# Two-layer modulated transformer trunk with feed-forwards and three-branch token mixing

A Trainium2 kernel in Tile, and a series of changes to it. Each change is traced through the code, then its result is given.

For each of two layers, `trunk` runs `ffn`, `mixing` and `ffn` again over 256 tokens held as two 128-row tiles `x_t`, with `pre` and `post` applying RMS normalisation, modulation and the gated residual. Weights stream from DRAM through three `raw` slots and most are split by ScalarE and VectorE into F32R `hi` and `lo` halves, so that `mm3` builds near-fp32 products from three TensorE matmuls in PSUM. `mixing` joins a gated MLP branch, an attention branch with compressed keys and two causal parts, and a short convolution branch. The generators `mod_cols` and `mod_gate` compute modulation vectors in small steps between the other work. Temporaries share slots by tag, chiefly `s4` (4 KiB), `s2` (2 KiB) and `yt` (4 KiB), and Tile orders all engines by data dependencies and slot releases.

## The inputs

The reference program's inputs, by name, type and shape:

~~~text
x: float32 [1, 256, 1024]
c: float32 [1, 1024]
mod_w: float32 [2, 1024, 9216]
mod_b: float32 [2, 9216]
norm_g: float32 [2, 6, 1024]
ffn_w13: float32 [2, 2, 1024, 5632]
ffn_w2: float32 [2, 2, 2816, 1024]
w_in: float32 [2, 1024, 3864]
gm_ln_g: float32 [2, 512]
gm_ln_b: float32 [2, 512]
gm_ws: float32 [2, 4, 128, 128]
gm_bs: float32 [2, 4, 128]
cmp_pe: float32 [2, 2, 32, 64]
cmp_w1: float32 [2, 2, 2048, 128]
cmp_w2: float32 [2, 2, 128, 64]
conv_w: float32 [2, 3, 512]
w_branch: float32 [2, 3, 512, 1024]
w_gate: float32 [2, 1024, 3072]
w_out: float32 [2, 1024, 1024]
~~~

## The kernel

This version passes the check below.

~~~python
from collections import deque
from contextlib import ExitStack
import concourse.bass as bass
import concourse.tile as tile
from concourse import mybir
from concourse._compat import with_exitstack
from concourse.masks import make_identity
F32 = mybir.dt.float32
F32R = mybir.dt.float32r
BF16 = mybir.dt.bfloat16
AF = mybir.ActivationFunctionType
ALU = mybir.AluOpType
AX = mybir.AxisListType
PSUM = bass.MemoryType.PSUM
L = 2
S = 256
D = 1024
FF = 2816
P = 128
NT = 2
NCH = FF // 256
EPS = 1e-6
NEG = -1e30
GELU_C = 0.035677408136300125
GELU_K = 22.363860002236387
RAW_BUFS = 3
UNIT_BUFS = 8
HOLD_CH = 4
S4 = 9
S2 = 6
N_PAIRS = L * (2 * 33 + 40 + 36)
def consts():
    import numpy as np
    o = {}
    pos = np.arange(S, dtype=np.float32)
    inv = (1.0 / (500000.0 ** (np.arange(0, 16, 2, dtype=np.float32) / 16.0))).astype(np.float32)
    ang = (pos[:, None] * inv[None, :]).astype(np.float32)
    cos, sin = np.cos(ang).astype(np.float32), np.sin(ang).astype(np.float32)
    cos16 = np.concatenate([cos, cos], 1).reshape(NT, P, 16).transpose(1, 0, 2)
    sin16 = np.concatenate([sin, sin], 1).reshape(NT, P, 16).transpose(1, 0, 2)
    q = np.arange(P)
    diag = np.where(q[None, :] <= q[:, None], 0.0, NEG).astype(np.float32)
    t = np.arange(S).reshape(NT, P).T
    end = np.arange(15) * 16 + 31
    ok = end[None, None, :] <= t[:, :, None]
    cbias = np.where(ok, 0.0, NEG).astype(np.float32)
    cone = ok.astype(np.float32)
    o["rope"] = np.concatenate([cos16.reshape(P, 32), sin16.reshape(P, 32)], 1)
    o["mask"] = np.concatenate([diag, cbias.reshape(P, 30), cone.reshape(P, 30)], 1)
    return o
@with_exitstack
def trunk(ctx: ExitStack, tc: tile.TileContext, order, x_in, c_in, wst, smalls, gmws, ng_rows, modb, lnrows, rope_c, mask_c, out):
    nc = tc.nc
    E = ctx.enter_context
    cp = E(tc.tile_pool(name="cp", bufs=1))
    rawp = E(tc.tile_pool(name="rawp", bufs=RAW_BUFS))
    wp = E(tc.tile_pool(name="wp", bufs=UNIT_BUFS))
    sp = E(tc.tile_pool(name="sp", bufs=1))
    ps_y = E(tc.tile_pool(name="ps_y", bufs=2, space=PSUM))
    ps_m = E(tc.tile_pool(name="ps_m", bufs=2, space=PSUM))
    ps_t = E(tc.tile_pool(name="ps_t", bufs=2, space=PSUM))
    V, A, G, T = nc.vector, nc.scalar, nc.gpsimd, nc.tensor
    def s4(name, shape=(P, NT, 512), dt=F32):
        return sp.tile(list(shape), dt, name=name, tag="s4", bufs=S4)
    def s2(name, shape=(P, NT, 256), dt=F32):
        return sp.tile(list(shape), dt, name=name, tag="s2", bufs=S2)
    def yt_tile(name, shape, dt=F32R):
        return sp.tile(list(shape), dt, name=name, tag="yt", bufs=6)
    def sm(name, shape, bufs=4):
        return sp.tile(list(shape), F32, name=name, tag=name, bufs=bufs)
    def y_tile(name):
        return ps_y.tile([P, 2, 512], F32, name=name, tag="y")
    def m_tile(name):
        return ps_m.tile([P, 512], F32, name=name, tag="m")
    def t_tile(name):
        return ps_t.tile([P, 512], F32, name=name, tag="t")
    sizes = [("cT", 8), ("ngT", L * 3 * 8), ("mbT", L * 6 * 8), ("conv", L * 12), ("pe", L * 32), ("bs", L * 4), ("cw2", L * 256)]
    tot = sum(n for _, n in sizes)
    sml = cp.tile([P, tot], F32, name="sml")
    nc.sync.dma_start(sml, smalls)
    view, at = {}, 0
    for n, w in sizes:
        view[n] = sml[:, at : at + w]
        at += w
    x_t = [cp.tile([P, D], F32, name=f"x{t}") for t in range(NT)]
    rope = cp.tile([P, 2, NT, 16], F32, name="rope")
    mask = cp.tile([P, 188], F32, name="mask")
    ident = cp.tile([P, P], F32, name="ident")
    make_identity(nc, ident)
    ones_r = cp.tile([P, P], F32R, name="ones_r")
    G.memset(ones_r.bitcast(F32), 1.0)
    mhalf = cp.tile([P, 16], F32, name="mhalf")
    G.memset(mhalf, -0.5)
    kcB = cp.tile([P, 2, 30], F32, name="kcB")
    G.memset(kcB, 0.0)
    cact = cp.tile([P, 8], F32, name="cact")
    cth = cp.tile([P, 8], F32, name="cth")
    A.activation(cth, view["cT"], AF.Tanh, scale=0.5)
    V.scalar_tensor_tensor(out=cact, in0=cth, scalar=1.0, in1=view["cT"], op0=ALU.add, op1=ALU.mult)
    V.tensor_scalar(cact, cact, 0.5, None, op0=ALU.mult)
    crow = cp.tile([P, D], F32, name="crow")
    cro2 = s4("cro2", (P, D))
    nc.sync.dma_start(cro2, bass.AP(tensor=c_in.tensor, offset=c_in.offset, ap=[[0, P], [1, D]]))
    A.activation(crow, cro2, AF.Tanh, scale=0.5)
    V.scalar_tensor_tensor(out=crow, in0=crow, scalar=1.0, in1=cro2, op0=ALU.add, op1=ALU.mult)
    V.tensor_scalar(crow, crow, 0.5, None, op0=ALU.mult)
    def load(desc, cols=2048):
        i = len(order)
        order.append(desc)
        raw = rawp.tile([P, 2048], F32, name="raw", tag="raw")
        nc.sync.dma_start(raw[:, :cols], wst[i, :, :cols])
        return raw
    def units(desc, width=1024):
        raw = load(desc, 2 * width)
        res = []
        for u in range(2):
            hi = wp.tile([P, 1024], F32R, name="hi", tag="hi")
            lo = wp.tile([P, 1024], F32R, name="lo", tag="lo")
            src = raw[:, u * width : (u + 1) * width]
            A.activation(hi[:, :width], src, AF.Copy)
            V.tensor_tensor(lo[:, :width], src, hi[:, :width].bitcast(F32), ALU.subtract)
            res.append((hi, lo))
        return res
    def mm3(o, xh, xl, wh, wl, start, stop):
        T.matmul(o, lhsT=xh, rhs=wh, start=start, stop=False)
        T.matmul(o, lhsT=xh, rhs=wl, start=False, stop=False)
        T.matmul(o, lhsT=xl, rhs=wh, start=False, stop=stop)
    def rows(ap2, n):
        return bass.AP(tensor=ap2.tensor, offset=ap2.offset, ap=[[0, P], [1, n]])
    mods = {}
    def mod_cols(l, i):
        raw_c = cp.tile([P, 8, 2], F32, name="mraw", tag="mraw", bufs=2)
        o = cp.tile([P, 8, 2], F32, name="mcol", tag="mcol", bufs=2)
        mods[(l, i)] = o
        mb = view["mbT"][:, (l * 3 + i) * 16 : (l * 3 + i + 1) * 16].rearrange("p (j k) -> p k j", j=2)
        for k in range(8):
            raw = load(("modT", l, i, k))
            for j in range(2):
                V.scalar_tensor_tensor(out=raw[:, j * D : (j + 1) * D], in0=raw[:, j * D : (j + 1) * D], scalar=1.0, in1=crow, op0=ALU.mult, op1=ALU.mult, accum_out=raw_c[:, k, j : j + 1])
            if l == 0 and i == 0:
                V.tensor_tensor(o[:, k], raw_c[:, k], mb[:, k], ALU.add)
                V.scalar_tensor_tensor(out=o[:, k, 1:2], in0=o[:, k, 1:2], scalar=1.0, in1=view["ngT"][:, k : k + 1], op0=ALU.add, op1=ALU.mult)
            if k < 7:
                yield
        if not (l == 0 and i == 0):
            V.tensor_tensor(o, raw_c, mb, ALU.add)
            V.scalar_tensor_tensor(out=o[:, :, 1], in0=o[:, :, 1], scalar=1.0, in1=view["ngT"][:, (l * 3 + i) * 8 : (l * 3 + i + 1) * 8], op0=ALU.add, op1=ALU.mult)
        yield
    def mod_gate(l, i):
        acc = cp.tile([P, D], F32, name="acc", tag="acc", bufs=1)
        G.memset(acc, 0.0)
        G.dma_start(acc[0:1, :], modb[l, 3 * i + 2])
        for h in range(4):
            raw = load(("mod", l, 3 * i + 2, h))
            for u in range(2):
                k = 2 * h + u
                V.scalar_tensor_tensor(out=acc, in0=raw[:, u * D : (u + 1) * D], scalar=cact[:, k : k + 1], in1=acc, op0=ALU.mult, op1=ALU.add)
            if h < 3:
                yield
        o = cp.tile([P, D], F32, name="gate", tag="gate", bufs=1)
        nc.sync.dma_start(o, rows(ng_rows[l, i], D))
        ah, al = s4("ah", (P, D), F32R), s4("al", (P, D), F32R)
        A.activation(ah, acc, AF.Copy)
        V.tensor_tensor(al, acc, ah.bitcast(F32), ALU.subtract)
        for h in range(2):
            pt = t_tile("modg")
            hs = slice(h * 512, (h + 1) * 512)
            T.matmul(pt, lhsT=ones_r, rhs=ah[:, hs], start=True, stop=False)
            T.matmul(pt, lhsT=ones_r, rhs=al[:, hs], start=False, stop=True)
            V.scalar_tensor_tensor(out=o[:, hs], in0=pt, scalar=1.0 if i == 1 else 0.5, in1=o[:, hs], op0=ALU.mult, op1=ALU.mult)
        mods[(l, i, "g")] = o
        yield
    jobs = deque()
    def mod_step(n=1):
        for _ in range(n):
            while jobs:
                try:
                    next(jobs[0])
                    break
                except StopIteration:
                    jobs.popleft()
    def mod_all():
        while jobs:
            mod_step()
    def rstd(name, ss, n):
        v = sm(name + "v", [P, 1])
        V.tensor_scalar(v, ss, 1.0 / n, EPS, op0=ALU.mult, op1=ALU.add)
        r = sm(name + "r", [P, 1])
        G.tensor_tensor(r, v, mhalf[:, 0:1], ALU.pow)
        return r
    def junk():
        return cp.tile([P, D], BF16, name="junk", tag="junk", bufs=1)
    def post(t, y, g):
        yf = y.rearrange("p a b -> p (a b)")
        ss = sm("ssy", [P, 1])
        A.activation(junk(), yf, AF.Square, accum_out=ss)
        u = s4("u", (P, D))
        V.tensor_tensor(u, yf, g, ALU.mult)
        r = rstd("ry", ss, D)
        V.scalar_tensor_tensor(out=x_t[t], in0=u, scalar=r, in1=x_t[t], op0=ALU.mult, op1=ALU.add)
    def pre(t, hT, mc):
        ss = sm("ssx", [P, 1])
        A.activation(junk(), x_t[t], AF.Square, accum_out=ss)
        r = rstd("rx", ss, D)
        xn = s4("xn", (P, D))
        V.tensor_scalar(xn, x_t[t], r, None, op0=ALU.mult)
        h32 = s4("h32", (P, 8, P))
        for hh in range(2):
            pt = t_tile("xT")
            for i in range(4):
                k = 4 * hh + i
                T.transpose(out=pt[:, i * P : (i + 1) * P], in_=xn[:, k * P : (k + 1) * P], identity=ident)
            for i in range(4):
                k = 4 * hh + i
                if hh == 0:
                    V.tensor_scalar(h32[:, k], pt[:, i * P : (i + 1) * P], mc[:, k, 1:2], mc[:, k, 0:1], op0=ALU.mult, op1=ALU.add)
                else:
                    A.activation(h32[:, k], pt[:, i * P : (i + 1) * P], AF.Identity, scale=mc[:, k, 1:2], bias=mc[:, k, 0:1])
            ks = slice(4 * hh, 4 * hh + 4)
            ts = slice(t * P, (t + 1) * P)
            A.activation(hT[0][:, ks, ts], h32[:, ks], AF.Copy)
            V.tensor_tensor(hT[1][:, ks, ts], h32[:, ks], hT[0][:, ks, ts].bitcast(F32), ALU.subtract)
    def hT_tiles():
        return [cp.tile([P, 8, S], F32R, name=f"hT{i}", tag=f"hT{i}", bufs=1) for i in range(2)]
    def proj(o, t, hT, us, width, kpu=2):
        n = len(us) * kpu
        for k in range(n):
            hi, lo = us[k // kpu]
            c = (k % kpu) * width
            ts = slice(t * P, (t + 1) * P)
            mm3(o, hT[0][:, k, ts], hT[1][:, k, ts], hi[:, c : c + width], lo[:, c : c + width], k == 0, k == n - 1)
    def ffn(l, f, hT, nxt):
        hid = {}
        def chunk_units(j):
            return units(("w13", l, f, j, 0)) + units(("w13", l, f, j, 1))
        def chunk_t(j, t, us, st):
            pm = m_tile("gu")
            proj(pm, t, hT, us, 512)
            if t == 0:
                st["h"] = s2("ht")
            h = st["h"][:, t]
            A.activation(h, pm[:, :256], AF.Tanh, scale=0.5)
            V.scalar_tensor_tensor(out=h, in0=h, scalar=1.0, in1=pm[:, :256], op0=ALU.add, op1=ALU.mult)
            V.tensor_tensor(h, h, pm[:, 256:], ALU.mult)
        def chunk_end(j, st):
            pt = t_tile("hT")
            for t in range(NT):
                for k in range(2):
                    T.transpose(out=pt[:, k * S + t * P : k * S + (t + 1) * P], in_=st["h"][:, t, k * P : (k + 1) * P], identity=ident)
            o = yt_tile("hid", (P, 2, 512))
            A.activation(o[:, 0], pt, AF.Copy, scale=0.5)
            V.scalar_tensor_tensor(out=o[:, 1], in0=pt, scalar=0.5, in1=o[:, 0].bitcast(F32), op0=ALU.mult, op1=ALU.subtract)
            hid[j] = o
        y = [None, None]
        def down_t(j, t, us):
            if j == 0:
                y[t] = y_tile("yf")
            for k in range(2):
                kt = 2 * j + k
                hi, lo = us[k]
                c = slice(k * S + t * P, k * S + (t + 1) * P)
                for n in range(2):
                    ns = slice(n * 512, (n + 1) * 512)
                    mm3(y[t][:, n], hid[j][:, 0, c], hid[j][:, 1, c], hi[:, ns], lo[:, ns], kt == 0, kt == 2 * NCH - 1)
        st = [{}, {}]
        us = [chunk_units(0), chunk_units(1)]
        for t in range(NT):
            for j in range(2):
                chunk_t(j, t, us[j], st[j])
                if t == 1:
                    chunk_end(j, st[j])
        mod_step(2)
        first_held = NCH - HOLD_CH
        for j in range(2, NCH):
            if j - 2 < first_held:
                w = units(("w2", l, f, j - 2))
                for t in range(NT):
                    down_t(j - 2, t, w)
            uu, sj = chunk_units(j), {}
            for t in range(NT):
                chunk_t(j, t, uu, sj)
            chunk_end(j, sj)
            mod_step(2 if j < 4 else 1)
        for j in range(NCH - 2, first_held):
            w = units(("w2", l, f, j))
            for t in range(NT):
                down_t(j, t, w)
        mod_all()
        held = {j: units(("w2", l, f, j)) for j in range(first_held, NCH)}
        hT2 = None
        g = mods[(l, 2 * f, "g")]
        for t in range(NT):
            for j in range(first_held, NCH):
                down_t(j, t, held[j])
            post(t, y[t], g)
            if nxt is not None:
                if t == 0:
                    hT2 = hT_tiles()
                pre(t, hT2, mods[nxt])
            else:
                nc.sync.dma_start(out[0, t * P : (t + 1) * P, :], x_t[t])
        return hT2
    def transposed(src, name):
        for h in range(2):
            pt = t_tile(name)
            for i in range(2):
                for t in range(NT):
                    T.transpose(out=pt[:, i * S + t * P : i * S + (t + 1) * P], in_=src[:, t, (2 * h + i) * P : (2 * h + i + 1) * P], identity=ident)
            yield h, pt.rearrange("p (a b) -> p a b", a=2)
    def mixing(l, hT, nxt):
        def in_units(lo_c, n):
            return units(("in", l, ((lo_c, n),), 0)) + units(("in", l, ((lo_c, n),), 1))
        def chunk(us, name, width=512):
            o = y_tile(name)
            for t in range(NT):
                proj(o[:, t, :width], t, hT, us, width)
            return o
        C0 = 1024 + 512 + 768 + 24
        u_cg, u_xt = in_units(C0 + 512, 512), in_units(C0 + 1024, 512)
        p_cg, p_xt = None, None
        for t in range(NT):
            if t == 0:
                p_cg = y_tile("cg")
            proj(p_cg[:, t], t, hT, u_cg, 512)
            if t == 0:
                p_xt = y_tile("xt")
            proj(p_xt[:, t], t, hT, u_xt, 512)
        h2 = s4("h2")
        A.activation(h2, p_cg, AF.Copy)
        V.tensor_tensor(h2, h2, p_xt, ALU.mult)
        mod_step(1)
        p_bg = chunk(in_units(C0, 512), "bg")
        h2T = s4("h2T", (P, 4, S))
        for h, pt in transposed(h2, "h2t"):
            A.activation(h2T[:, 2 * h : 2 * h + 2], pt, AF.Copy)
        cv = s4("cv", (P, 4, S))
        for k in range(4):
            w = [view["conv"][:, (l * 4 + k) * 3 + i : (l * 4 + k) * 3 + i + 1] for i in range(3)]
            V.tensor_scalar(cv[:, k], h2T[:, k], w[2], None, op0=ALU.mult)
            V.scalar_tensor_tensor(out=cv[:, k, 1:], in0=h2T[:, k, : S - 1], scalar=w[1], in1=cv[:, k, 1:], op0=ALU.mult, op1=ALU.add)
            V.scalar_tensor_tensor(out=cv[:, k, 2:], in0=h2T[:, k, : S - 2], scalar=w[0], in1=cv[:, k, 2:], op0=ALU.mult, op1=ALU.add)
        bg = s4("bg")
        A.activation(bg, p_bg, AF.Copy)
        yT = {}
        yT[2] = [yt_tile("yTc", (P, 4, S)) for _ in range(2)]
        for h, pt in transposed(bg, "bgt"):
            hs = slice(2 * h, 2 * h + 2)
            V.tensor_tensor(cv[:, hs], cv[:, hs], pt, ALU.mult)
            A.activation(yT[2][0][:, hs], cv[:, hs], AF.Copy)
            V.tensor_tensor(yT[2][1][:, hs], cv[:, hs], yT[2][0][:, hs].bitcast(F32), ALU.subtract)
        mod_step(1)
        ws = s2("ws", (P, 4, P))
        nc.sync.dma_start(ws, gmws[l])
        G.affine_select(out=ws, in_=ws, pattern=[[0, 4], [1, P]], compare_op=ALU.is_ge, fill=0.0, base=0, channel_multiplier=-1)
        wsh, wsl = s2("wsh", (P, 4, P), F32R), s2("wsl", (P, 4, P), F32R)
        A.activation(wsh, ws, AF.Copy)
        V.tensor_tensor(wsl, ws, wsh.bitcast(F32), ALU.subtract)
        ln = s4("ln", (P, 2, 512))
        nc.sync.dma_start(ln.rearrange("p a b -> p (a b)"), rows(lnrows[l], 1024))
        def gelu2(o, xx, p):
            A.activation(p, xx, AF.Square)
            V.scalar_tensor_tensor(out=p, in0=p, scalar=GELU_K, in1=xx, op0=ALU.add, op1=ALU.mult)
            A.activation(p, p, AF.Tanh, scale=GELU_C)
            V.scalar_tensor_tensor(out=o, in0=p, scalar=1.0, in1=xx, op0=ALU.add, op1=ALU.mult)
        p_v = chunk(in_units(512, 512), "v")
        v2 = s4("v2")
        gelu2(v2, p_v, v2)
        st = sm("bst", [P, NT, 6], bufs=1)
        mv = sm("mv", [P, NT, 2], bufs=1)
        for t in range(NT):
            V.bn_stats(out=st[:, t], in_=v2[:, t])
            V.bn_aggr(out=mv[:, t], in_=st[:, t])
        vv = sm("lnv", [P, NT], bufs=1)
        V.tensor_scalar(vv, mv[:, :, 1], 0.25, EPS, op0=ALU.mult, op1=ALU.add)
        vr = sm("lnr", [P, NT], bufs=1)
        G.tensor_tensor(vr, vv, mhalf[:, 0:2], ALU.pow)
        V.tensor_scalar(vr, vr, 0.5, None, op0=ALU.mult)
        for t in range(NT):
            V.tensor_scalar(v2[:, t], v2[:, t], mv[:, t, 0:1], vr[:, t : t + 1], op0=ALU.subtract, op1=ALU.mult)
        V.tensor_tensor(v2, v2, ln[:, 0:1].to_broadcast([P, NT, 512]), ALU.mult)
        V.tensor_tensor(v2, v2, ln[:, 1:2].to_broadcast([P, NT, 512]), ALU.add)
        vh, vl = s4("vh", dt=F32R), s4("vl", dt=F32R)
        A.activation(vh, v2, AF.Copy)
        V.tensor_tensor(vl, v2, vh.bitcast(F32), ALU.subtract)
        mod_step(1)
        p_u = chunk(in_units(0, 512), "u")
        u2, gp = s4("u2"), s4("gp")
        gelu2(u2, p_u, gp)
        mod_step(1)
        p_q = chunk(in_units(1024, 512), "q")
        qraw = s4("qraw")
        A.activation(qraw, p_q, AF.Copy)
        qrot = s4("qrot", (P, NT, 8, 64))
        V.tensor_copy(qrot.rearrange("p t h d -> p t (h d)"), qraw)
        p_sv = y_tile("sv")
        sv = p_sv.rearrange("p a (b n c) -> p (a b) n c", b=2, n=2)
        for g in range(4):
            gs = slice(g * P, (g + 1) * P)
            mm3(sv[:, g], wsh[:, g], wsl[:, g], vh[:, :, gs], vl[:, :, gs], True, True)
        ya = s4("ya")
        for g in range(4):
            gs = slice(g * P, (g + 1) * P)
            V.scalar_tensor_tensor(out=ya[:, :, gs], in0=sv[:, g], scalar=view["bs"][:, l * 4 + g : l * 4 + g + 1], in1=u2[:, :, gs], op0=ALU.add, op1=ALU.mult)
        yT[0] = [yt_tile("yTa", (P, 4, S)) for _ in range(2)]
        for h, pt in transposed(ya, "yat"):
            hs = slice(2 * h, 2 * h + 2)
            A.activation(yT[0][0][:, hs], pt, AF.Copy, scale=0.5)
            V.scalar_tensor_tensor(out=yT[0][1][:, hs], in0=pt, scalar=0.5, in1=yT[0][0][:, hs].bitcast(F32), op0=ALU.mult, op1=ALU.subtract)
        mod_step(1)
        KV = 1024 + 512
        kv = [(KV + 128 * i, 128) for i in range(6)]
        cA = (kv[2], kv[4], kv[0], (KV + 768, 24))
        cB = (kv[1], kv[3], kv[5])
        uA = units(("in", l, cA, 0), 816) + units(("in", l, cA, 1), 816)
        p_a = chunk(uA, "kva", 408)
        krot = s4("krot", (P, NT, 4, 2, 64))
        kvc = s4("kvc", (P, NT, 4, 2, 64))
        for t in range(NT):
            for i in range(2):
                A.activation(krot[:, t, :, i], p_a[:, t, 0:256].rearrange("p (b d) -> p b d", d=64), AF.Copy)
                A.activation(kvc[:, t, 0:2, i], p_a[:, t, 256:384].rearrange("p (b d) -> p b d", d=64), AF.Copy)
        sg = sm("sg", [P, NT, 8, 3], bufs=1)
        A.activation(sg.rearrange("p t h b -> p t (h b)"), p_a[:, :, 384:408], AF.Tanh, scale=0.5)
        V.tensor_scalar(sg, sg, 0.5, 0.5, op0=ALU.mult, op1=ALU.add)
        uB = units(("in", l, cB, 0), 768) + units(("in", l, cB, 1), 768)
        p_b = chunk(uB, "kvb", 384)
        vd = s4("vd", (P, NT, 4, 2, 64))
        for t in range(NT):
            src = p_b[:, t, 128:384].rearrange("p (b d) -> p b d", d=64)
            for i in range(2):
                A.activation(vd[:, t, :, i], src, AF.Copy)
                A.activation(kvc[:, t, 2:4, i], p_b[:, t, 0:128].rearrange("p (b d) -> p b d", d=64), AF.Copy)
        mod_step(1)
        nh = 8
        for buf in (krot.rearrange("p t h i d -> p t (h i) d"), qrot):
            mc, ms = s2("mc", (P, NT, nh, 16)), s2("ms", (P, NT, nh, 16))
            cs = [rope[:, i].unsqueeze(2).to_broadcast([P, NT, nh, 16]) for i in range(2)]
            V.tensor_tensor(mc, buf[:, :, :, 0:16], cs[0], ALU.mult)
            V.tensor_tensor(ms, buf[:, :, :, 0:16], cs[1], ALU.mult)
            V.tensor_tensor(buf[:, :, :, 0:8], mc[:, :, :, 0:8], ms[:, :, :, 8:16], ALU.subtract)
            V.tensor_tensor(buf[:, :, :, 8:16], mc[:, :, :, 8:16], ms[:, :, :, 0:8], ALU.add)
        qT, qrT, kT = s4("qT", (P, 4, S)), s4("qrT", (P, 4, S)), s4("kT", (P, 4, S))
        for src, dst in ((qraw, qT), (qrot.rearrange("p t h d -> p t (h d)"), qrT)):
            for h, pt in transposed(src, "qt"):
                A.activation(dst[:, 2 * h : 2 * h + 2], pt, AF.Copy)
        kc2 = s4("kc2", (P, 4, S))
        for src, dst in ((kvc, kc2), (krot, kT)):
            for h in range(2):
                pt = t_tile("kt")
                p3 = pt.rearrange("p (a b) -> p a b", a=2)
                for i in range(2):
                    for t in range(NT):
                        T.transpose(out=p3[:, i, t * P : (t + 1) * P], in_=src[:, t, 2 * h + i].rearrange("p a d -> p (a d)"), identity=ident)
                hs = slice(2 * h, 2 * h + 2)
                if dst is kT:
                    A.activation(dst[:, hs], p3, AF.Copy)
                else:
                    A.activation(dst[0:64, hs], p3[0:64], AF.Copy)
                    A.activation(dst[64:128, hs, 0 : S - 1], p3[64:128, :, 1:S], AF.Copy)
        vcd = sm("vcd", [15, 2, P], bufs=1)
        for kind in range(2):
            w1 = load(("cw1", l, kind))
            blk = s2("blk", (P, 16, 2, 15))
            src = kc2[:, 2 * kind]
            src = bass.AP(tensor=src.tensor, offset=src.offset, ap=[src.ap[0], [2, 16], [S, 2], [16, 15]])
            pe = view["pe"][:, (l * 2 + kind) * 16 : (l * 2 + kind + 1) * 16]
            pe = pe.unsqueeze(2).unsqueeze(3).to_broadcast([P, 16, 2, 15])
            V.tensor_tensor(blk, src, pe, ALU.add)
            ph = m_tile("ph")
            for k in range(16):
                T.matmul(ph[:, :30], lhsT=w1[:, k * P : (k + 1) * P], rhs=blk[:, k].rearrange("p g n -> p (g n)"), start=k == 0, stop=k == 15)
            gg, g2 = sm("cgp", [P, 30], bufs=2), sm("cg2", [P, 30], bufs=2)
            gelu2(g2, ph[:, :30], gg)
            w2 = view["cw2"][:, (l * 2 + kind) * P : (l * 2 + kind + 1) * P]
            po = t_tile("po")
            if kind == 0:
                T.matmul(po[:, :30], lhsT=w2, rhs=g2, start=True, stop=True)
                for i in range(2):
                    rs = slice(64 * i, 64 * i + 64)
                    A.activation(kcB[rs, :, 15 * i : 15 * i + 15], po[rs, :30].rearrange("p (g n) -> p g n", g=2), AF.Copy, scale=0.5)
            else:
                for g in range(2):
                    T.matmul(po[0:15, g * P : (g + 1) * P], lhsT=g2[:, g * 15 : (g + 1) * 15], rhs=w2, start=True, stop=True)
                A.activation(vcd.rearrange("p g d -> p (g d)"), po[0:15, :256], AF.Copy, scale=0.5)
        pcv = m_tile("pc")[:, :240].rearrange("p (t h n) -> p t h n", t=NT, h=8)
        for t in range(NT):
            for hp in range(4):
                T.matmul(pcv[:, t, 2 * hp : 2 * hp + 2].rearrange("p h n -> p (h n)"), lhsT=qT[:, hp, t * P : (t + 1) * P], rhs=kcB[:, hp // 2], start=True, stop=True)
        pc = sm("pcs", [P, NT, 8, 15], bufs=1)
        cbias = mask[:, 128:158].rearrange("p (t n) -> p t n", t=NT)
        cone = mask[:, 158:188].rearrange("p (t n) -> p t n", t=NT)
        for t in range(NT):
            V.scalar_tensor_tensor(out=pc[:, t], in0=pcv[:, t], scalar=0.125, in1=cbias[:, t : t + 1].to_broadcast([P, 8, 15]), op0=ALU.mult, op1=ALU.add)
        cmx = sm("cmx", [P, NT, 8], bufs=1)
        V.tensor_reduce(cmx, pc, axis=AX.X, op=ALU.max)
        V.tensor_tensor(pc, pc, cmx.unsqueeze(3).to_broadcast([P, NT, 8, 15]), ALU.subtract)
        A.activation(pc, pc, AF.Exp)
        csum = sm("csum", [P, NT, 8], bufs=1)
        V.tensor_reduce(csum, pc, axis=AX.X, op=ALU.add)
        V.tensor_tensor(pc, pc, cone.unsqueeze(2).to_broadcast([P, NT, 8, 15]), ALU.mult)
        V.reciprocal(csum, csum)
        V.tensor_tensor(csum, csum, sg[:, :, :, 0], ALU.mult)
        V.tensor_tensor(pc, pc, csum.unsqueeze(3).to_broadcast([P, NT, 8, 15]), ALU.mult)
        yT[1] = [yt_tile("yTb", (P, 4, S)) for _ in range(2)]
        for t in range(NT):
            nk = (t + 1) * P
            for g in range(2):
                pT = {}
                for br in range(2):
                    for kt in range(t + 1):
                        pT[br, kt] = s2("pT", (P, 4, P))
                pcT = s2("pcT", (P, 4, P))
                prob = []
                for hl in range(4):
                    h = 4 * g + hl
                    rs = slice(64 * (h % 2), 64 * (h % 2) + 64)
                    sc = m_tile("sc").rearrange("p (b n) -> p b n", b=2)
                    for br in range(2):
                        T.matmul(sc[:, br, :nk], lhsT=qrT[rs, h // 2, t * P : (t + 1) * P], rhs=kT[rs, 2 * br + g, :nk], start=True, stop=True)
                    dg = sc[:, :, t * P : nk]
                    V.tensor_tensor(dg, dg, mask[:, 0:128].unsqueeze(1).to_broadcast([P, 2, P]), ALU.add)
                    mx, nsum = sm("mx", [P, 2]), sm("nsum", [P, 2])
                    V.tensor_reduce(mx, sc[:, :, :nk], axis=AX.X, op=ALU.max)
                    V.tensor_scalar(mx, mx, -0.125, None, op0=ALU.mult)
                    pr = s2("pr")
                    for br in range(2):
                        A.activation(pr[:, br, :nk], sc[:, br, :nk], AF.Exp, scale=0.125, bias=mx[:, br : br + 1], accum_out=nsum[:, br : br + 1])
                    V.reciprocal(nsum, nsum)
                    V.tensor_tensor(nsum, nsum, sg[:, t, h, 1:3], ALU.mult)
                    for br in range(2):
                        V.tensor_scalar(pr[:, br, :nk], pr[:, br, :nk], nsum[:, br : br + 1], None, op0=ALU.mult)
                    prob.append(pr)
                    tp = t_tile("pt")
                    n = 0
                    for br in range(2):
                        for kt in range(t + 1):
                            T.transpose(out=tp[:, n * P : (n + 1) * P], in_=pr[:, br, kt * P : (kt + 1) * P], identity=ident)
                            n += 1
                    n = 0
                    for br in range(2):
                        for kt in range(t + 1):
                            A.activation(pT[br, kt][:, hl], tp[:, n * P : (n + 1) * P], AF.Copy)
                            n += 1
                tp = t_tile("pct")
                for hl in range(4):
                    T.transpose(out=tp[0:15, hl * P : (hl + 1) * P], in_=pc[:, t, 4 * g + hl], identity=ident)
                A.activation(pcT[0:15].rearrange("p h q -> p (h q)"), tp[0:15], AF.Copy)
                po = m_tile("pv")
                T.matmul(po, lhsT=vcd[:, g], rhs=pcT[0:15].rearrange("p h q -> p (h q)"), start=True, stop=False)
                for br in range(2):
                    for kt in range(t + 1):
                        T.matmul(po, lhsT=vd[:, kt, 2 * br + g].rearrange("p a d -> p (a d)"), rhs=pT[br, kt].rearrange("p h q -> p (h q)"), start=False, stop=br == 1 and kt == t)
                pv = po.rearrange("p (a b q) -> p a b q", a=2, b=2)
                ts = slice(t * P, (t + 1) * P)
                for i in range(2):
                    rs = slice(64 * i, 64 * i + 64)
                    hs = slice(2 * g, 2 * g + 2)
                    A.activation(yT[1][0][rs, hs, ts], pv[rs, :, i], AF.Copy)
                    V.tensor_tensor(yT[1][1][rs, hs, ts], pv[rs, :, i], yT[1][0][rs, hs, ts].bitcast(F32), ALU.subtract)
        merged = [None, None]
        def gate(b, n):
            p = chunk(units(("gate", l, b, n, 0)) + units(("gate", l, b, n, 1)), "gt")
            th = s4("th")
            A.activation(th, p, AF.Tanh, scale=0.5)
            return th
        def branch(b, n, th, first):
            us = units(("br", l, b, n))
            p = y_tile("br")
            for t in range(NT):
                proj(p[:, t], t, yT[b], us, 512)
            V.scalar_tensor_tensor(out=th, in0=th, scalar=1.0, in1=p, op0=ALU.add, op1=ALU.mult)
            if first:
                merged[n] = th
            else:
                V.tensor_tensor(merged[n], merged[n], th, ALU.add)
        for b in (0, 2):
            for n in range(2):
                th = gate(b, n)
                branch(b, n, th, b == 0)
                mod_step(1)
        ths = [gate(1, 0), gate(1, 1)]
        mod_step(2)
        mT = hT_tiles()
        for n in range(2):
            branch(1, n, ths[n], False)
            for h, pt in transposed(merged[n], "mt"):
                hs = slice(4 * n + 2 * h, 4 * n + 2 * h + 2)
                A.activation(mT[0][:, hs], pt, AF.Copy, scale=0.5)
                V.scalar_tensor_tensor(out=mT[1][:, hs], in0=pt, scalar=0.5, in1=mT[0][:, hs].bitcast(F32), op0=ALU.mult, op1=ALU.subtract)
        mod_all()
        wo = []
        for h in range(4):
            wo += units(("out", l, h))
        g = mods[(l, 1, "g")]
        hT2 = None
        for t in range(NT):
            y = y_tile("yo")
            ts = slice(t * P, (t + 1) * P)
            for k in range(8):
                for n in range(2):
                    ns = slice(n * 512, (n + 1) * 512)
                    mm3(y[:, n], mT[0][:, k, ts], mT[1][:, k, ts], wo[k][0][:, ns], wo[k][1][:, ns], k == 0, k == 7)
            post(t, y, g)
            if t == 0:
                hT2 = hT_tiles()
            pre(t, hT2, mods[nxt])
        return hT2
    jobs.append(mod_cols(0, 0))
    mod_all()
    for t in range(NT):
        nc.sync.dma_start(x_t[t], x_in[0, t * P : (t + 1) * P, :])
    nc.sync.dma_start(rope.rearrange("p a t d -> p (a t d)"), rope_c)
    nc.sync.dma_start(mask, mask_c)
    hT = hT_tiles()
    for t in range(NT):
        pre(t, hT, mods[(0, 0)])
    for l in range(L):
        jobs.extend([mod_gate(l, 0), mod_cols(l, 1)])
        hT = ffn(l, 0, hT, (l, 1))
        jobs.extend([mod_gate(l, 1), mod_cols(l, 2)])
        hT = mixing(l, hT, (l, 2))
        jobs.append(mod_gate(l, 2))
        if l + 1 < L:
            jobs.append(mod_cols(l + 1, 0))
        hT = ffn(l, 1, hT, (l + 1, 0) if l + 1 < L else None)
def pack(inp, order):
    import numpy as np
    st = np.zeros((N_PAIRS, P, 2048), np.float32)
    def put(i, blocks):
        at = 0
        for b in blocks:
            st[i, :, at : at + b.shape[1]] = b
            at += b.shape[1]
    def kt(w, k):
        return w[k * P : (k + 1) * P]
    for i, d in enumerate(order):
        kind, l = d[0], d[1]
        if kind == "w13":
            w, j = inp["ffn_w13"][l, d[2]], d[3]
            cols = [(256 * j, 256), (FF + 256 * j, 256)]
            put(i, [kt(w, k)[:, c : c + n] for k in range(4 * d[4], 4 * d[4] + 4) for c, n in cols])
        elif kind == "w2":
            put(i, [kt(inp["ffn_w2"][l, d[2]], 2 * d[3] + k) for k in range(2)])
        elif kind == "in":
            w = inp["w_in"][l]
            put(i, [kt(w, k)[:, c : c + n] for k in range(4 * d[3], 4 * d[3] + 4) for c, n in d[2]])
        elif kind == "gate":
            w, c = inp["w_gate"][l], D * d[2] + 512 * d[3]
            put(i, [kt(w, k)[:, c : c + 512] for k in range(4 * d[4], 4 * d[4] + 4)])
        elif kind == "br":
            put(i, [kt(inp["w_branch"][l, d[2]], k)[:, 512 * d[3] : 512 * d[3] + 512] for k in range(4)])
        elif kind == "out":
            put(i, [kt(inp["w_out"][l], 2 * d[2] + k) for k in range(2)])
        elif kind == "cw1":
            put(i, [kt(inp["cmp_w1"][l, d[2]], k) for k in range(16)])
        elif kind == "mod":
            put(i, [kt(inp["mod_w"][l], 2 * d[3] + k)[:, D * d[2] : D * d[2] + D] for k in range(2)])
        else:
            w = inp["mod_w"][l]
            put(i, [w[:, D * (3 * d[2] + j) + P * d[3] : D * (3 * d[2] + j) + P * d[3] + P].T for j in range(2)])
    return st
def kernel(**inputs):
    import numpy as np
    import concourse.bacc as _bacc
    from concourse.bass_utils import run_bass_kernel_spmd as _run
    inp = {k: np.ascontiguousarray(v) for k, v in inputs.items()}
    arrays = {"x_dram": inp["x"], "c_dram": inp["c"]}
    ng = inp["norm_g"]
    smalls = [
        inp["c"].reshape(8, P).T,
        ng[:, 0::2].reshape(L * 3, 8, P).transpose(2, 0, 1).reshape(P, -1),
        inp["mod_b"].reshape(L, 3, 3, 8, P)[:, :, :2].transpose(4, 0, 1, 2, 3).reshape(P, -1),
        inp["conv_w"].reshape(L, 3, 4, P).transpose(3, 0, 2, 1).reshape(P, -1),
        inp["cmp_pe"].reshape(L, 2, 16, P).transpose(3, 0, 1, 2).reshape(P, -1),
        inp["gm_bs"].transpose(2, 0, 1).reshape(P, -1),
        np.concatenate([inp["cmp_w2"]] * 2, 3).transpose(2, 0, 1, 3).reshape(P, -1),
    ]
    arrays["smalls_dram"] = np.concatenate(smalls, 1)
    arrays["gmws_dram"] = np.ascontiguousarray(inp["gm_ws"].transpose(0, 3, 1, 2))
    arrays["ng_dram"] = np.ascontiguousarray(ng[:, 1::2])
    arrays["modb_dram"] = inp["mod_b"].reshape(L, 9, 1, D)
    arrays["ln_dram"] = np.concatenate([inp["gm_ln_g"], inp["gm_ln_b"]], 1)
    cst = consts()
    arrays["rope_dram"] = cst["rope"]
    arrays["mask_dram"] = cst["mask"]
    nc = _bacc.Bacc("TRN2", target_bir_lowering=False, num_devices=1)
    aps = {k: nc.dram_tensor(k, a.shape, F32, kind="ExternalInput").ap() for k, a in arrays.items()}
    wst = nc.dram_tensor("w_dram", (N_PAIRS, P, 2048), F32, kind="ExternalInput").ap()
    out = nc.dram_tensor("out_0_dram", (1, S, D), F32, kind="ExternalOutput").ap()
    order = []
    with tile.TileContext(nc) as tc:
        trunk(tc, order, aps["x_dram"], aps["c_dram"], wst, aps["smalls_dram"], aps["gmws_dram"], aps["ng_dram"], aps["modb_dram"], aps["ln_dram"], aps["rope_dram"], aps["mask_dram"], out)
    assert len(order) == N_PAIRS
    arrays["w_dram"] = pack(inp, order)
    r = _run(nc, [arrays], core_ids=[0])
    return r.results[0]["out_0_dram"]
~~~

## The check

Each version is built for the chip and then run in the instruction-level simulator with its race detector on. The run must end, and the outputs must be finite and agree with the reference within bounds. A version can fail by a data race (a PSUM bank conflict among them), a semaphore race, a deadlock, NaN or inf, wrong values, a read of memory that it has not written, or a refusal by the build. The simulator fills memory that was never written with NaN and refuses most reads of bytes that still belong to an earlier tile. Tile gives a tile its slot at its first write; tiles of one tag take their slots in the order in which the code first writes them, while other ready work may be reordered; a deadlock over slots is found when the kernel is built.

## Change 1, to the kernel above

~~~diff
--- before.py
+++ after.py
@@ -61,9 +61,9 @@
     ps_t = E(tc.tile_pool(name="ps_t", bufs=2, space=PSUM))
     V, A, G, T = nc.vector, nc.scalar, nc.gpsimd, nc.tensor
     def s4(name, shape=(P, NT, 512), dt=F32):
-        return sp.tile(list(shape), dt, name=name, tag="s4", bufs=S4)
+        return sp.tile(list(shape), dt, name=name, tag="s4", bufs=9)
     def s2(name, shape=(P, NT, 256), dt=F32):
-        return sp.tile(list(shape), dt, name=name, tag="s2", bufs=S2)
+        return sp.tile(list(shape), dt, name=name, tag="s2", bufs=8)
     def yt_tile(name, shape, dt=F32R):
         return sp.tile(list(shape), dt, name=name, tag="yt", bufs=6)
     def sm(name, shape, bufs=4):
~~~

The change writes the slot counts of `s4` and `s2` as literals, keeping nine for `s4` and giving `s2` eight in place of six. Two things are to be checked: whether the two further `s2` slots fit in a partition beside `cp`, `rawp`, `wp` and the rest of `sp`, and whether the `pT`, `pcT` and `pr` tiles of the attention loop obtain slots without a cyclic wait.

Before `sp` is placed, `rawp` holds 3 × 8 = 24 KiB per partition and `wp` holds 2 tags × 8 × 4 = 64 KiB. `cp` holds about 43.6 KiB: `hT0` and `hT1` 16, `x0` and `x1` 8, `crow`, `acc` and `gate` 12, `junk` 2, `sml` about 3, and small tiles about 2.6. The Trainium skill, page "SBUF — State Buffer", puts the usable part of a partition at about 208 KiB, so about 76.4 KiB remain.

In `sp`, `s4` takes 9 × 4 = 36 KiB, `s2` now 8 × 2 = 16 and `yt` 6 × 4 = 24, together 76 KiB. The `sm` tiles come on top: `vcd` alone reserves 1 KiB on every partition and `pcs` nearly another, with almost 4 KiB in all. The demand is nearly 80 KiB, so the pool `sp` does not fit.

The attention loop would find its slots: at `t` = 1 four `pT` tiles stay with one `pr`, then with `pcT`, five of eight. The build refuses the pool whatever that order is.

Verdict: the build refuses it.

Result: the version was refused by the build.

~~~text
ValueError: Not enough space for pool "sp" with 79.90625 kb per partition, max_allocated=0 in MemoryType.SB. There was 76.25 kb per partition left
  Pool allocated at kernel.py:58
  line 692, in kernel: trunk(tc, order, aps["x_dram"], aps["c_dram"], wst, aps["smalls_dram"], aps["gmws_dram"], aps["ng_dram"], aps["modb_dram"], aps["ln_dram"], aps["rope_dram"], aps["mask_dram"], out)
~~~

## Change 2, to the kernel above

~~~diff
--- before.py
+++ after.py
@@ -136,7 +136,7 @@
         for k in range(8):
             raw = load(("modT", l, i, k))
             for j in range(2):
-                V.scalar_tensor_tensor(out=raw[:, j * D : (j + 1) * D], in0=raw[:, j * D : (j + 1) * D], scalar=1.0, in1=crow, op0=ALU.mult, op1=ALU.mult, accum_out=raw_c[:, k, j : j + 1])
+                V.scalar_tensor_tensor(out=junk(), in0=raw[:, j * D : (j + 1) * D], scalar=1.0, in1=crow, op0=ALU.mult, op1=ALU.mult, accum_out=raw_c[:, k, j : j + 1])
             if l == 0 and i == 0:
                 V.tensor_tensor(o[:, k], raw_c[:, k], mb[:, k], ALU.add)
                 V.scalar_tensor_tensor(out=o[:, k, 1:2], in0=o[:, k, 1:2], scalar=1.0, in1=view["ngT"][:, k : k + 1], op0=ALU.add, op1=ALU.mult)
~~~

The change sends the elementwise output of the `mod_cols` products to a BF16 `junk()` tile instead of back into `raw`, keeping `accum_out` into `raw_c`. Two things are to be checked: whether `raw_c` receives sums of fp32 products independent of the BF16 output dtype, and whether the single `junk` slot passes between these tiles and those of `pre` and `post` without a race or cyclic wait.

Each `scalar_tensor_tensor` multiplies 1024 F32 elements of `raw` by `crow`. It has two results: the element stream, now sent to `junk()`, and `accum_out`, one column of the F32 tile `raw_c`. The Trainium skill, page "VectorE: DVE Perf Modes", states that the engine computes in fp32 and that the accumulator is written out by its own read instruction. BF16 therefore narrows only the stream, which no line reads, and `raw_c` gets the sum of fp32 products.

`junk` is `[P, D]`, so the stream writes 1024 elements, as many as it reads, into the slot that already exists. Every `junk` tile has a single accessor, the instruction that writes it. Its slot is released when that instruction completes, and Tile makes the next writer, on VectorE or ScalarE, wait for this.

A writer's operands, `raw`, `crow`, `x_t[t]` or `yf`, come from earlier lines, and each `raw` is fully read before the code's next `load`. Each of these waits points backward in the code, so the `junk` slot closes no circle.

Verdict: it passes the check.

Result: the version passed the check.

## Change 3, to the kernel above

~~~diff
--- before.py
+++ after.py
@@ -65,7 +65,7 @@
     def s2(name, shape=(P, NT, 256), dt=F32):
         return sp.tile(list(shape), dt, name=name, tag="s2", bufs=S2)
     def yt_tile(name, shape, dt=F32R):
-        return sp.tile(list(shape), dt, name=name, tag="yt", bufs=6)
+        return sp.tile(list(shape), dt, name=name, tag="s4", bufs=S4)
     def sm(name, shape, bufs=4):
         return sp.tile(list(shape), F32, name=name, tag=name, bufs=bufs)
     def y_tile(name):
~~~

The change moves the tiles of `yt_tile` from their own six-slot tag `yt` to the tag `s4`, whose slot count stays `S4`. Two things are to be checked: whether nine slots cover the `yT` pairs and every other `s4` tile live with them in `mixing`, in first-write order, and whether the `hid` tiles of `ffn` leave slots for `ah`, `al`, `u`, `xn` and `h32`.

`yTc`, `yTa`, `yTb` and `hid` have 1024 four-byte elements each, one `s4` slot. When `vd` is first written, `yTc` (2), `yTa` (2), `qraw`, `qrot`, `krot` and `kvc` are held: nine with `vd`. `qT` is the tenth and takes the slot of `qraw`. The last readers of `qraw`, the transposes of `h` = 1, write the second `ps_t` slot and need nothing from `qT`, so they run first and free it. `qrT`, `kc2` and `kT` likewise follow `qrot`, `kvc` and `krot`, since the preceding copies have emptied `ps_t`. After `kc2` and `qT` end, seven remain, and the `yTb` pair makes nine. `gate` then reaches eight: six `yT` tiles and two `th`.

In `ffn`, `first_held` is 7, so `hid[7]` to `hid[10]` stay to the end; `u`, `xn` and `h32` make seven. `ah` and `al` come after `chunk_end` of chunk 2, beside `hid[1]` and `hid[2]`. In `mixing` they come at the fourth `mod_step`, beside `yTc` (2), `vh`, `vl` and `u2`: seven. Nine slots suffice throughout.

Verdict: it passes the check.

Result: the version passed the check.
